# A change to a kernel

A Trainium2 kernel in raw Bass. Each change is traced through the code before it is run; then its result is given, and at the end why.

## The inputs

From the reference program:

~~~python
D_MODEL = 2048
BATCH = 1
SEQ = 256
DEPTH = 2
MIX_WIDTH = D_MODEL
HEAD_DIM = 128
ATTN_WIDTH = MIX_WIDTH // 2
N_HEADS = ATTN_WIDTH // HEAD_DIM
POOL_WIDTH = MIX_WIDTH - ATTN_WIDTH
POOL_WINDOWS = (2, 4, 8, 16)
N_POOL_GROUPS = len(POOL_WINDOWS)
POOL_GROUP = POOL_WIDTH // N_POOL_GROUPS
IN_WIDTH = 3 * ATTN_WIDTH + POOL_WIDTH
DILATED_CONFIGS = ((128, 1), (512, 4), (2048, 16))
Q_BLOCK = 64
ROPE_DIM = HEAD_DIM // 4
ROPE_THETA = 500000.0
D_FF = 4 * D_MODEL
EPS = 1e-6
NEG_BIG = -1e30
kernel_name = "hybrid_dilated_attn_multiscale_pool_encoder"
_drawn_inputs = setup_inputs
def setup_inputs(seed: int = 0) -> dict:
    key = jax.random.key(seed)
    ks = jax.random.split(key, 16)
    f32 = jnp.float32
    def gain(k, n):
        return 1.0 + 0.05 * jax.random.normal(k, (DEPTH, n), f32)
    x = jax.random.normal(ks[0], (BATCH, SEQ, D_MODEL), f32)
    positions = jnp.broadcast_to(jnp.arange(SEQ, dtype=jnp.int32), (BATCH, SEQ))
    return {
        "x": x,
        "positions": positions,
        "g_mix_pre": gain(ks[1], D_MODEL),
        "w_in": jax.random.normal(ks[2], (DEPTH, D_MODEL, IN_WIDTH), f32) * D_MODEL ** -0.5,
        "g_attn_out": gain(ks[3], ATTN_WIDTH),
        "w_pool": jax.random.normal(ks[4], (DEPTH, N_POOL_GROUPS, POOL_GROUP, POOL_GROUP), f32) * POOL_GROUP ** -0.5,
        "pool_scale": 1.0 + 0.1 * jax.random.normal(ks[5], (DEPTH, POOL_WIDTH), f32),
        "g_pool_out": gain(ks[6], POOL_WIDTH),
        "w_out": jax.random.normal(ks[7], (DEPTH, MIX_WIDTH, D_MODEL), f32) * MIX_WIDTH ** -0.5,
        "g_mix_post": gain(ks[8], D_MODEL),
        "g_ffn_pre": gain(ks[9], D_MODEL),
        "w_up": jax.random.normal(ks[10], (DEPTH, D_MODEL, D_FF), f32) * D_MODEL ** -0.5,
        "w_down": jax.random.normal(ks[11], (DEPTH, D_FF, D_MODEL), f32) * D_FF ** -0.5,
        "g_ffn_post": gain(ks[12], D_MODEL),
    }
def setup_inputs(seed=0):
    import zlib
    import numpy as np
    out = dict(_drawn_inputs(seed))
    spreads = {}
    factors = {}
    for name, (base, spread) in spreads.items():
        noise = np.random.default_rng([zlib.crc32(name.encode()), seed]).standard_normal(out[name].shape)
        drawn = base * np.exp(spread * noise) if base else spread * noise
        out[name] = __import__('jax').numpy.asarray(drawn.astype(out[name].dtype))
    for name, factor in factors.items():
        out[name] = (out[name] * factor).astype(out[name].dtype)
    return out
~~~

## The kernel

This version passes the check below. Parts that the changes do not touch are left out, as marked.

~~~python
import numpy as np
import concourse.bass as bass
from concourse import mybir
F32 = mybir.dt.float32
F32R = mybir.dt.float32r
I32 = mybir.dt.int32
ALU = mybir.AluOpType
ACT = mybir.ActivationFunctionType
AX = mybir.AxisListType
P = 128
D = 2048
SEQ = 256
DEPTH = 2
T = SEQ // P
HALF_W = D // 2
# ... lines 16 to 19 left out
ROPE = 32
# ... lines 21 to 23 left out
CH = 512
KT = D // P
PAIRS = 4
FF_GROUPS = D_FF // D
UNITS_A = 8
CHUNKS = D // CH
# ... lines 30 to 51 left out
G_MIX, G_FFN, G_ATTN, G_POOL, G_SCALE, G_LAYER = 0, 16, 32, 40, 48, 56
# ... lines 53 to 62 left out
RING = 2 * PAIRS
RAW = PAIRS
# ... lines 65 to 69 left out
def build(nc, x_in, positions, g_mix_pre, w_in, g_attn_out, w_pool, pool_scale, g_pool_out,
          w_out, g_mix_post, g_ffn_pre, w_up, w_down, g_ffn_post, out):
    top = [((nc.sbuf_base + 31) // 32) * 32]
    def region(nbytes):
        at = top[0]
# ... lines 75 to 77 left out
    def at(name, shape, dtype, offset):
        return nc.alloc_sbuf_tensor_at(name, shape, dtype, offset=offset)
# ... lines 80 to 82 left out
    raw = own("raw", [P, RAW, 2 * CH])
# ... lines 84 to 87 left out
    h_hi, h_lo = h_both[:, :, 0, :], h_both[:, :, 1, :]
# ... lines 89 to 99 left out
    u_sum = [at(f"u_sum{n}", [P, 2, wide_row], F32, r_u + 8 * wide_row * n) for n in range(2)]
    rstd_row = at("rstd_row", [P, SEQ], F32, r_u + 16 * wide_row)
    u_t = at("u_t", [P, 8, wide_row], F32, r_u + 16 * wide_row + 4 * SEQ)
    y_sq = at("y_sq", [P, 2, 2 * SEQ], F32, r_f + 4 * KT * SEQ)
    y_sum = at("y_sum", [P, 2 * SEQ], F32, r_f + 4 * KT * SEQ + 16 * SEQ)
    r_acc = region(4 * T * D)
    acc = at("acc", [P, T, D], F32, r_acc)
    pooled_t = at("pooled_t", [P, 2 * len(WINDOWS), SEQ], F32, r_acc)
    tmp_i = at("tmp_i", [P, T, SEQ], I32, r_acc + 4 * D)
    tmp = [at(f"tmp{n}", [P, T, SEQ], F32, r_acc + 4 * D + 2048 * (n + 1)) for n in range(3)]
    r_qkv = region(4 * 6 * T * CH)
# ... lines 111 to 116 stand in the diff
    xg = at("xg", [P, XG_SLOTS, CH], F32, r_xg)
    rope_tmp = at("rope_tmp", [P, 4, 4, 4, ROPE // 2], F32, r_xg)
    ident = own("ident", [P, P])
    bias = own("bias", [P, T, SEQ])
    over_count = own("over_count", [P, len(WINDOWS), SEQ])
    rows_mix = at("rows_mix", [2 * KT, P], F32, r_f)
    rows_others = at("rows_others", [5 * KT, P], F32, r_f + 4 * P)
    gains_d = own("gains_d", [P, 2, DEPTH + 1, KT])
    gains_half = own("gains_half", [P, 3, DEPTH + 1, KT // 2])
    gain = own("gain", [P, G_LAYER])
# ... lines 127 to 141 left out
    rt_i = own("rt_i", [P, T, ROPE // 2], I32)
    pos_f = own("pos_f", [P, T])
    freq = own("freq", [P, ROPE // 2])
    acc_pair = [nc.alloc_psum_tensor(f"acc_pair{t}", [P, 2, CH], F32) for t in range(T)]
    acc_bank = [pair[:, 0, :] for pair in acc_pair]
    s_bank = [pair[:, 1, :] for pair in acc_pair]
    t_bank = [nc.alloc_psum_tensor(f"t_bank{n}", [P, CH], F32) for n in range(2)]
    o_bank = nc.alloc_psum_tensor("o_bank", [P, CH], F32)
    ssa_bank = nc.alloc_psum_tensor("ssa_bank", [P, CH], F32)
    sem = nc.alloc_semaphore
# ... lines 152 to 159 stand in the diff
    hi_made, lo_made, w_used = sem("hi_made"), sem("lo_made"), sem("w_used")
    acc_done = sem("acc_done")
    acc_free = [sem(f"acc_free{t}") for t in range(T)]
    tb_done = [sem(f"tb_done{n}") for n in range(2)]
    tb_free = [sem(f"tb_free{n}") for n in range(2)]
    x_ready, xg_ready = sem("x_ready"), sem("xg_ready")
    st_hi, st_lo = sem("st_hi"), sem("st_lo")
    h_hi_made, h_lo_made = sem("h_hi_made"), sem("h_lo_made")
    sq_done, mean_ready, rstd_ready = sem("sq_done"), sem("mean_ready"), sem("rstd_ready")
    x_squared = sem("x_squared")
    post_ready, last_ready = sem("post_ready"), sem("last_ready")
    f_ready, fhi_made, flo_made = sem("f_ready"), sem("fhi_made"), sem("flo_made")
    setup_done, gains_turned, gains_ready, gain_ready = (sem("setup_done"), sem("gains_turned"),
                                                         sem("gains_ready"), sem("gain_ready"))
    ident_made, table_step, count_ready, bias_ready = (sem("ident_made"), sem("table_step"),
                                                      sem("count_ready"), sem("bias_ready"))
    angle_ready, rope_table_ready = sem("angle_ready"), sem("rope_table_ready")
    row_done, row_ready = sem("row_done"), sem("row_ready")
    u_step, pooled_ready, y_done = sem("u_step"), sem("pooled_ready"), sem("y_done")
    y_squared, y_hi_made, y_lo_made = sem("y_squared"), sem("y_hi_made"), sem("y_lo_made")
    y_summed, ssy_done = sem("y_summed"), sem("ssy_done")
    rope_step = sem("rope_step")
    s_done, score_ready, max_ready = sem("s_done"), sem("score_ready"), sem("max_ready")
    exp_done, rden_ready, prob_ready = sem("exp_done"), sem("rden_ready"), sem("prob_ready")
    o_done, o_squared, o_summed = sem("o_done"), sem("o_squared"), sem("o_summed")
    ssa_done = sem("ssa_done")
    def h_cols(t):
        return slice(t * P, (t + 1) * P)
    def c_cols(c):
        return slice(c * CH, (c + 1) * CH)
    ld = bass.ds
    def f_out(dst, u, t):
        return dst[:, ld(u * 4, 4), h_cols(t)]
    def f_part(dst, u, b):
        return dst[:, ld(u * 4 + 2 * b, 2), :]
    def h_pair(l, h, i):
        return 2 * (l * 16 + h * 8 + i)
    def result_stands(eng, t, result, hu):
        if t == 0:
            eng.wait_ge(acc_done, result + 1)
        else:
            eng.wait_ge(w_used, RING + PAIRS * hu + PAIRS)
    with nc.Block() as block:
# ... lines 203 to 211 stand in the diff
                                 src.rearrange("a (k p) c -> p (a k) c", p=P)
                                 ).then_inc(raw_loaded[p], 16)
            def load_unit(w, l, row, col, hu):
                load_half(w, l, row, col, hu)
                load_half(w, l, row + HALF_W, col, hu + 1)
            def load_post_row(g, l):
                src = g[ld(l, 1), :].to_broadcast([P, D])
                sp.dma_start(post_row[:, :], src).then_inc(post_row_loaded, 16)
            def load_group(l, g):
                hu = l * HU_LAYER + HU_F + g * HU_GROUP
                with sp.Fori(0, CHUNKS) as u:
# ... lines 223 to 230 stand in the diff
                sp.dma_start(rows_others[row:row + n, :], g.rearrange("l (k p) -> (l k) p", p=P)
                             ).then_inc(others_loaded, 16)
# ... lines 233 to 243 stand in the diff
                             w_pool[ld(l, 1)].rearrange("a g (c p) d -> p (a g c) d", p=P)
                             ).then_inc(pool_w_loaded, 16)
                load_unit(w_in, l, 0, 3 * HALF_W + CH, hu + 4)
                with sp.Fori(1, 6) as u:
                    load_unit(w_in, l, 0, u * CH, hu + 4 + u * 2)
                sp.wait_ge(post_ready, T_INIT + l * POST_LAYER)
                if l > 0:
                    sp.wait_ge(last_ready, l * LAST_LAYER)
                load_post_row(g_mix_post, l)
                with sp.Fori(0, CHUNKS) as c:
                    load_half(w_out, l, HALF_W, c * CH, hu + HU_B1 + c)
# ... lines 255 to 258 left out
                sp.wait_ge(post_ready, T_INIT + l * POST_LAYER + POST_LAYER // 2)
                sp.wait_ge(last_ready, l * LAST_LAYER + 1)
# ... lines 261 to 263 left out
            for t in range(T):
                for c in range(CHUNKS):
                    sp.wait_ge(x_ready, 16 * DEPTH + t * CHUNKS + c + 1)
                    sp.dma_start(out_rows[t][:, c_cols(c)], x[:, t, c_cols(c)]).then_inc(stored, 16)
            sp.wait_ge(stored, 16 * T * CHUNKS)
        @block.tensor
        def _(pe):
            def pair(t, p, hu, half, hi, lo, k0, bank, first, last, result):
                slot = half * PAIRS + p
                begin, end = first and p == 0, last and p == PAIRS - 1
                if begin:
                    pe.wait_ge(acc_free[t], result + 1)
                if t == 0:
                    pe.wait_ge(lo_made, hu * PAIRS + p + 1 + RAW)
                for k in range(2):
                    kt = k0 + 2 * p + k
                    xh, xl = hi[:, kt, h_cols(t)], lo[:, kt, h_cols(t)]
                    wh = w_hi[:, slot, c_cols(k)]
                    wl = w_lo[:, slot, c_cols(k)]
                    pe.matmul(bank[:, :], xh, wh, start=begin and k == 0, stop=False)
                    pe.matmul(bank[:, :], xh, wl, start=False, stop=False)
                    mm = pe.matmul(bank[:, :], xl, wh, start=False, stop=end and k == 1)
                if t == 1:
                    mm.then_inc(w_used, 1)
                elif end:
                    mm.then_inc(acc_done, 1)
            def unit(hu, result, hi, lo, before=None):
                for n in range(4):
                    t, half = n // 2, n % 2
                    for p in range(PAIRS):
                        if before is not None:
                            before(n, p)
                        pair(t, p, hu + half, half, hi, lo, 8 * half, acc_bank[t],
                             half == 0, half == 1, result)
            def turned_unit(hu, result, before=None):
                runs = (("high", (0, 1)), ("low", (0, 1, 2, 3)), ("high", (2, 3, 4, 5)),
                        ("low", (4, 5, 6, 7)), ("high", (6, 7)))
                for b in range(2):
                    pe.wait_ge(acc_free[b], result + 1)
                    reached = 0
                    for part, slots in runs:
                        for slot in slots:
                            half, p = slot // PAIRS, slot % PAIRS
                            again = slot < reached
                            if not again:
# ... lines 309 to 311 left out
                                if b == 0:
                                    pe.wait_ge(lo_made, (hu + half) * PAIRS + p + 1 + RAW)
                            for m in range(2):
                                for k in range(2):
                                    col = k * CH + (2 * b + m) * P
                                    x_both = h_both[:, 2 * slot + k, :, :]
                                    if part == "high":
                                        mm = pe.matmul(acc_pair[b][:, m, :],
# ... lines 320 to 323 left out
                                    else:
                                        mm = pe.matmul(acc_pair[b][:, m, 0:SEQ],
                                                       w_lo[:, slot, col:col + P],
                                                       x_both[:, 0, :], start=False, stop=False)
                            if b == 1 and again:
                                mm.then_inc(w_used, 1)
                    if b == 0:
                        mm.then_inc(acc_done, 1)
            def h_turns(l, h, which):
                for i in which:
                    t, c = i // CHUNKS, i % CHUNKS
                    pe.wait_ge(x_ready, l * 16 + 8 * h + i + 1)
                    if i >= 2:
                        pe.wait_ge(h_lo_made, h_pair(l, h, i - 1))
                    for j in range(4):
                        tr = pe.transpose(t_bank[i % 2][:, h_cols(j)],
                                          x[:, t, c * CH + j * P:c * CH + (j + 1) * P],
                                          ident[:, :])
                    tr.then_inc(tb_done[i % 2], 1)
            def h_first_unit(l, h):
                def before(n, p):
                    if (n, p) == (1, 2):
                        h_turns(l, h, (4, 5))
                    if (n, p) == (2, 1):
                        h_turns(l, h, (6, 7))
                    pe.wait_ge(h_lo_made, h_pair(l, h, 2 * n + p // 2) + p % 2 + 1)
                return before
# ... lines 351 to 379 stand in the diff
                        for t in range(T):
                            mm = pe.matmul(o_bank[:, h_cols(t)],
                                           rstd[:, COL_X1 + t:COL_X1 + t + 1].to_broadcast([P, P]),
                                           ident[:, :], start=True, stop=True)
                        mm.then_inc(row_done, 1)
                turned_unit(hu0 + 2, a0 + 1)
                turned_unit(hu0 + 4, a0 + 2, spread_rstd)
                with pe.Fori(3, 6) as u:
                    unit(hu0 + u * 2, a0 + u, h_hi, h_lo)
                def pool_out(g):
# ... lines 390 to 392 left out
                    for m in range(2):
                        for ct in range(2):
                            mm = pe.matmul(s_bank[g % 2][:, m * SEQ:(m + 1) * SEQ],
                                           w_pool_s[:, 2 * g + ct, m * P:(m + 1) * P],
                                           pooled_t[:, 2 * g + ct, :], start=ct == 0, stop=ct == 1)
                    mm.then_inc(y_done, 1)
                def sum_y():
                    pe.wait_ge(y_summed, l * 4 + 4)
                    for t in range(T):
                        for m in range(2):
                            mm = pe.matmul(ssa_bank[:, T + t:T + t + 1],
                                           y_sum[:, m * SEQ + t * P:m * SEQ + (t + 1) * P],
                                           ones[:, :], start=m == 0, stop=m == 1)
                    mm.then_inc(ssy_done, 1)
                def turn_qk(c):
                    if c == 0:
                        pe.wait_ge(rope_step, l * 12 + 12)
                    for e in range(2):
# ... lines 411 to 413 left out
                        for n, first_unit in enumerate((2, 4)):
                            for t in range(T):
                                tr = pe.transpose(
                                    t_bank[e][:, n * SEQ + t * P:n * SEQ + (t + 1) * P],
                                    proj[:, first_unit + h // 4, t, h_cols(h % 4)], ident[:, :])
                        tr.then_inc(tb_done[e], 1)
                def scores(c):
                    for e in range(2):
# ... lines 422 to 426 left out
                        for t in range(T):
                            mm = pe.matmul(s_bank[e][:, t * SEQ:(t + 1) * SEQ],
                                           qk_t[:, e, h_cols(t)], qk_t[:, e, SEQ:2 * SEQ],
                                           start=True, stop=True)
                        mm.then_inc(s_done, 1)
                def turn_probs(c):
                    for e in range(2):
                        pe.wait_ge(prob_ready, l * HEADS + 2 * c + e + 1)
                        pe.wait_ge(tb_free[e], l * 8 + 2 * c + 1)
                        for kt in range(T):
                            for t in range(T):
                                tr = pe.transpose(
                                    t_bank[e][:, kt * SEQ + t * P:kt * SEQ + (t + 1) * P],
                                    probs[:, e, t, h_cols(kt)], ident[:, :])
                        tr.then_inc(tb_done[e], 1)
                def mix_values(c):
# ... lines 443 to 448 left out
                    for e in range(2):
                        h = 2 * c + e
                        pe.wait_ge(tb_free[e], l * 8 + 2 * c + 2)
                        for kt in range(T):
                            mm = pe.matmul(o_bank[:, e * SEQ:(e + 1) * SEQ],
# ... lines 454 to 487 left out
                for c0 in range(0, CHUNKS, 2):
                    for t in range(T):
                        for c in (c0, c0 + 1):
                            for p in range(PAIRS):
# ... lines 492 to 498 left out
                                if (c, t, p) == (0, 0, 0):
                                    pe.wait_ge(o_summed, l * 4 + 4)
                                    for tt in range(T):
                                        for e in range(2):
                                            o = e * SEQ + tt * P
                                            mm = pe.matmul(ssa_bank[:, tt:tt + 1],
# ... lines 505 to 511 left out
                def turn_f(t):
                    pe.wait_ge(f_ready, l * 32 + t + 1)
                    for j in range(4):
                        tr = pe.transpose(t_bank[t][:, h_cols(j)], act_f[:, t, h_cols(j)],
                                          ident[:, :])
                    tr.then_inc(tb_done[t], 1)
                def group(g, first, last):
                    hu = hu0 + HU_F + g * HU_GROUP
                    r = a0 + ACC_F + g * (2 * CHUNKS)
                    if first:
                        h_before = h_first_unit(l, 1)
# ... lines 523 to 551 left out
        def _(act):
            def split_hi(hu, half, which=range(PAIRS)):
                for p in which:
                    act.wait_ge(raw_loaded[p], hu * 16 + 16)
                    act.wait_ge(w_used, hu * PAIRS + p + 1)
                    act.copy(w_hi[:, half * PAIRS + p, :], raw[:, p, :]).then_inc(hi_made, 1)
            def h_hi_pair(bank, g, dst):
                for n in range(2):
                    for j in (2 * n, 2 * n + 1):
                        hi = act.mul(dst[:, j, :], bank[:, h_cols(j)],
                                     gain[:, g + j:g + j + 1])
                    hi.then_inc(h_hi_made, 1)
            def stationary_hi(i, dst, slot, k):
                act.wait_ge(xg_ready, i + 1)
                act.copy(dst, xg[:, slot, :].rearrange("p (k n) -> p k n", k=k)).then_inc(st_hi, 1)
            def h_chunks(l, h, which):
                for i in which:
                    t, c = i // CHUNKS, i % CHUNKS
                    act.wait_ge(tb_done[i % 2], l * TB_LAYER + (0, TB_H2)[h] + i // 2 + 1)
                    h_hi_pair(t_bank[i % 2], (G_MIX, G_FFN)[h] + 4 * c,
                              h_hi[:, 4 * c:4 * c + 4, h_cols(t)])
# ... lines 573 to 579 stand in the diff
                                   accum_out=ss_x[:, t, c:c + 1]).then_inc(sq_done, 1)
            def activate(l, t):
                result_stands(act, t, l * ACC_LAYER + ACC_F, l * HU_LAYER + HU_F + 1)
                act.activation(act_f[:, t, :], acc_bank[t][:, :], ACT.Relu
                               ).then_inc(acc_free[t], 1)
                act.wait_ge(acc_free[t], 1 + l * ACC_LAYER + ACC_F + 1)
                act.activation(act_f[:, t, :], act_f[:, t, :], ACT.Square
                               ).then_inc(f_ready, 1)
            def h_first_unit(l, h, hu):
                split_hi(hu + 1, 1, (1, 2, 3))
                h_chunks(l, h, (4, 5))
                if h:
                    activate(l, 0)
                else:
                    h_squares(l, h, 0, (0, 1))
                h_chunks(l, h, (6, 7))
                if not h:
                    h_squares(l, h, 0, (2, 3))
            def take_proj(l, u, t):
                act.wait_ge(rstd_ready, T + l * RS_LAYER + RS_X1 + t + 1)
                result_stands(act, t, l * ACC_LAYER + u, l * HU_LAYER + u * 2 + 1)
                act.mul(proj_out(u, t), acc_bank[t][:, :], rstd[:, COL_X1 + t:COL_X1 + t + 1]
                        ).then_inc(acc_free[t], 1)
            def proj_out(u, t):
# ... lines 604 to 628 stand in the diff
                split_hi(hu0 + 3, 1)
                take_proj(l, 0, 1)
                split_hi(hu0 + 4, 0)
                split_hi(hu0 + 5, 1)
                act.wait_ge(row_done, l + 1)
                act.copy(rstd_row[:, :], o_bank[:, 0:SEQ]).then_inc(row_ready, 1)
                split_hi(hu0 + 6, 0)
                split_hi(hu0 + 7, 1)
                with act.Fori(3, 6) as u:
                    take_proj(l, u, 0)
# ... lines 639 to 647 left out
                def y_parts(g):
# ... lines 649 to 651 left out
                    for m in range(2):
                        col = G_SCALE + 2 * g + m
# ... lines 654 to 657 left out
                    for m in range(2):
                        col = G_POOL + 2 * g + m
# ... lines 660 to 670 left out
                def take_qk(c):
                    for e in range(2):
                        act.wait_ge(tb_done[e], l * TB_LAYER + TB_QK + 2 * c + 1)
                        act.copy(qk_t[:, e, :], t_bank[e][:, :]).then_inc(tb_free[e], 1)
# ... lines 675 to 689 left out
                def take_probs_t(c):
                    for e in range(2):
                        act.wait_ge(tb_done[e], l * TB_LAYER + TB_QK + 2 * c + 2)
# ... lines 693 to 800 left out
        def _(dve):
            def split_lo(hu, half, which=range(PAIRS)):
                for p in which:
                    dve.wait_ge(hi_made, hu * PAIRS + p + 1)
                    slot = half * PAIRS + p
                    dve.tensor_tensor(w_lo[:, slot, :], raw[:, p, :],
                                      w_hi[:, slot, :].bitcast(F32), ALU.subtract
                                      ).then_inc(lo_made, 1)
# ... lines 809 to 815 left out
            def mean(col, src):
                dve.tensor_scalar(src, src, 1.0 / D, EPS, ALU.mult, ALU.add,
                                  accum_out=mean_sq[:, col:col + 1]).then_inc(mean_ready, 1)
            def add_posts(l, h, which):
                for i in which:
                    t, c = i // CHUNKS, i % CHUNKS
                    col = (COL_POST2, COL_POST1)[h] + t
# ... lines 823 to 833 left out
                    dve.scalar_tensor_tensor(x[:, t, c_cols(c)], part,
                                             rstd[:, col:col + 1], x[:, t, c_cols(c)],
                                             ALU.mult, ALU.add).then_inc(x_ready, 1)
            def last_gain(l, h, t, result):
                c = CHUNKS - 1
                dve.wait_ge(post_row_loaded, l * 32 + 16 * (2 - h))
                dve.wait_ge(acc_free[t], 1 + result + 1)
                dve.tensor_tensor(xg[:, POST_SLOT[h, t, c], :], acc[:, t, c_cols(c)],
                                  post_row[:, c_cols(c)], ALU.mult).then_inc(last_ready, 1)
            def h_chunks(l, h, which):
                for i in which:
                    t, c = i // CHUNKS, i % CHUNKS
                    g = (G_MIX, G_FFN)[h] + 4 * c
                    for n in range(2):
                        dve.wait_ge(h_hi_made, h_pair(l, h, i) + 2)
                        for j in (2 * n, 2 * n + 1):
                            lo = dve.scalar_tensor_tensor(
                                h_lo[:, 4 * c + j, h_cols(t)], t_bank[i % 2][:, h_cols(j)],
                                gain[:, g + j:g + j + 1],
                                h_hi[:, 4 * c + j, h_cols(t)].bitcast(F32),
                                ALU.mult, ALU.subtract)
# ... lines 855 to 861 stand in the diff
                    dve.scalar_tensor_tensor(xg[:, c % 2, :], part, 1.0, part, ALU.mult, ALU.mult,
                                             accum_out=ss_x[:, 1, c:c + 1]).then_inc(x_squared, 1)
            def mean_x(l, h, t):
                if h or t == 0:
                    dve.wait_ge(sq_done, l * SQ_LAYER + (0, SQ_H2)[h] + 4 + 4 * t)
                else:
                    dve.wait_ge(x_squared, (l + 1) * CHUNKS)
                mean((COL_X1, COL_X2)[h] + t, ss_x[:, t, :])
            def h_first_unit(l, h, hu, late=True):
                if late and h:
                    split_lo(hu + 1, 1, (1,))
                    add_posts(l, h, (4, 5))
                elif late:
                    add_posts(l, h, (4,))
                    split_lo(hu + 1, 1, (1,))
                    h_chunks(l, h, (3,))
                    add_posts(l, h, (5,))
                split_lo(hu + 1, 1, (2, 3))
                if late:
                    add_posts(l, h, (6, 7))
                h_chunks(l, h, range(4, 8))
                if not h:
                    mean_x(l, h, 0)
            dve.sem_inc(lo_made, RAW)
            dve.memset(ones[:, :], 1.0).then_inc(ones_made, 1)
            dve.memset(rstd[:, :], 1.0).then_inc(setup_done, 1)
            dve.memset(gains_d[:, :, DEPTH, :], 0.0).then_inc(setup_done, 1)
            dve.memset(gains_half[:, :, DEPTH, :], 0.0).then_inc(setup_done, 1)
            dve.wait_ge(gains_turned, 1)
            dve.tensor_copy(gain[:, G_MIX:G_MIX + KT], s_bank[0][:, 0:KT]).then_inc(gain_ready, 1)
# ... lines 892 to 933 stand in the diff
                xg0 = l * XG_LAYER
# ... lines 935 to 945 stand in the diff
                    steps[0] += 1
                    ins.then_inc(u_step, 1)
                    dve.wait_ge(u_step, steps[0])
                def turned_u(pos, b):
                    g = 2 * (pos - 1) + b
                    result_stands(dve, b, a0 + pos, hu0 + 2 * pos + 1)
                    dve.tensor_reduce(u_t[:, 2 * g:2 * g + 2, EDGE:EDGE + SEQ],
                                      acc_pair[b][:, :, :].rearrange("p k (s n) -> p k n s", s=2),
                                      AX.X, ALU.add).then_inc(acc_free[b], 1)
                def pool_rows(g):
                    u = u_t[:, 2 * g:2 * g + 2, :]
                    inner = u[:, :, EDGE:EDGE + SEQ]
                    dve.wait_ge(acc_free[g % 2], 1 + a0 + 1 + g // 2 + 1)
# ... lines 959 to 961 left out
                    lo, hi, now = 0, wide_row, u
                    for n in range(g + 1):
                        near, far = ((1, 0), (1, 1), (2, 2), (4, 4))[n]
                        lo, hi = lo + near, hi - far
# ... lines 966 to 973 left out
                    dve.tensor_tensor(part, part, inner, ALU.subtract).then_inc(pooled_ready, 1)
# ... lines 975 to 992 left out
                for t in range(T):
                    dve.wait_ge(acc_free[t], 1 + a0 + 6)
# ... lines 995 to 1001 left out
                    for n, (a, b) in enumerate(((x1, cs), (x2, sn), (x2, cs), (x1, sn))):
                        dve.tensor_tensor(rope_tmp[:, n], a, b, ALU.mult).then_inc(rope_step, 1)
# ... lines 1004 to 1009 left out
                def y_rest(g):
                    dve.wait_ge(y_hi_made, l * 4 + g + 1)
                    for m in range(2):
                        col = G_POOL + 2 * g + m
                        lo = dve.scalar_tensor_tensor(
# ... lines 1015 to 1203 left out
        def _(pool):
# ... lines 1205 to 1208 left out
            def h_first_unit(l, h):
                root(l, (RS_X1, RS_X2)[h], (COL_X1, COL_X2)[h])
                root(l, (RS_X1, RS_X2)[h] + 1, (COL_X1, COL_X2)[h] + 1)
# ... lines 1212 to 1241 left out
            def rope_tables():
                ang, theta_c, r, turns, p1, p2 = (a[:, :, :] for a in rt)
                q = rt_i[:, :, :]
                half = ROPE // 2
# ... lines 1246 to 1313 left out
            def count_rows():
                for n, w in enumerate(WINDOWS):
                    h = w // 2
                    row = over_count[:, n, :]
# ... lines 1318 to 1369 left out
~~~

## The check

Each version is built for the chip and then run in the instruction-level simulator with its race detector on. The run must end, and the outputs must be finite and agree with the reference within bounds. A version can fail by a data race, a semaphore race, a deadlock, NaN or inf, wrong values, a read of memory that it has not written, or a refusal by the build. The simulator fills memory that was never written with NaN and refuses most reads of bytes that still belong to an earlier tile.

## Change 1, to the kernel above

~~~diff
--- before.py
+++ after.py
@@ -111,6 +111,7 @@
     assert r_qkv == r_acc + 4 * T * D
     proj = at("proj", [P, UNITS_A, T, CH], F32, r_acc + 4 * D)
     junk = at("junk", [P, CH], F32, r_qkv + 4 * T * CH)
+    h_f = at("h_f", [P, T, 4, P], F32, r_qkv + 8 * T * CH)
     act_f = at("act_f", [P, T, CH], F32, r_qkv)
     post_row = own("post_row", [P, D])
     r_xg = region(4 * XG_SLOTS * CH)
@@ -152,8 +153,9 @@
     gains_loaded, others_loaded, pos_loaded = (sem("gains_loaded"), sem("others_loaded"),
                                                sem("pos_loaded"))
     ones_made, warm_done = sem("ones_made"), sem("warm_done")
-    x_loaded = [sem(f"x_loaded{n}") for n in range(3)]
+    x_loaded = [sem(f"x_loaded{n}") for n in range(2 * CHUNKS)]
     raw_loaded = [sem(f"raw_loaded{p}") for p in range(RAW)]
+    raw_used, h_f_ready = sem("raw_used"), sem("h_f_ready")
     pool_w_loaded = sem("pool_w_loaded")
     post_row_loaded = sem("post_row_loaded")
     stored = sem("stored")
@@ -203,9 +205,11 @@
         @block.sync
         def _(sp):
             x_rows = x_in[0].rearrange("(t p) d -> t p d", p=P)
-            sp.dma_start(x[:, 0, 0:D // 2], x_rows[0][:, 0:D // 2]).then_inc(x_loaded[0], 16)
-            def load_half(w, l, row, col, hu):
-                for p in range(PAIRS):
+            def load_x(t, c):
+                sp.dma_start(x[:, t, c_cols(c)], x_rows[t][:, c_cols(c)]
+                             ).then_inc(x_loaded[t * CHUNKS + c], 16)
+            def load_half(w, l, row, col, hu, which=range(PAIRS)):
+                for p in which:
                     sp.wait_ge(lo_made, hu * PAIRS + p + 1)
                     src = w[ld(l, 1), ld(row + p * 2 * P, 2 * P), ld(col, CH)]
                     sp.dma_start(raw[:, p, :].rearrange("p (k c) -> p k c", k=2),
@@ -223,8 +227,19 @@
                     load_unit(w_up, l, 0, g * D + u * CH, hu + u * 2)
                 with sp.Fori(0, CHUNKS) as c:
                     load_unit(w_down, l, g * D, c * CH, hu + 2 * CHUNKS + c * 2)
-            load_half(w_in, 0, 0, 0, 0)
-            sp.dma_start(x[:, 1, :], x_rows[1]).then_inc(x_loaded[2], 16)
+            load_x(0, 0)
+            load_half(w_in, 0, 0, 0, 0, (0,))
+            load_x(1, 0)
+            load_half(w_in, 0, 0, 0, 0, (1,))
+            load_x(0, 1)
+            load_half(w_in, 0, 0, 0, 0, (2,))
+            load_x(1, 1)
+            load_half(w_in, 0, 0, 0, 0, (3,))
+            for c in (2, 3):
+                for t in range(T):
+                    load_x(t, c)
+            sp.wait_ge(raw_used, 1)
+            load_half(w_in, 0, HALF_W, 0, 1, (0, 1))
             row = 0
             for g in (g_ffn_pre, g_attn_out, g_pool_out, pool_scale):
                 n = DEPTH * g.shape[1] // P
@@ -233,11 +248,11 @@
                 row += n
             sp.dma_start(pos_i[:, :], positions[0].rearrange("(t p) -> p t", p=P),
                          allow_slow_non_contiguous=True).then_inc(pos_loaded, 16)
+            load_half(w_in, 0, HALF_W, 0, 1, (2, 3))
             for l in range(DEPTH):
                 hu = l * HU_LAYER
                 if l > 0:
-                    load_half(w_in, l, 0, 0, hu)
-                load_half(w_in, l, HALF_W, 0, hu + 1)
+                    load_unit(w_in, l, 0, 0, hu)
                 load_unit(w_in, l, 0, 3 * HALF_W, hu + 2)
                 sp.wait_ge(acc_done, l * ACC_LAYER + 1)
                 sp.dma_start(w_pool_s[:, :, :],
@@ -351,29 +366,68 @@
             pe.sem_inc(w_used, RING)
             for n in range(2):
                 pe.sem_inc(acc_free[n], 1)
+            def idle_turns(n):
+                for j in range(n):
+                    pe.transpose(o_bank[:, h_cols(j % 4)], ident[:, :], ident[:, :])
             pe.wait_ge(ident_made, 2)
+            idle_turns(10)
             pe.wait_ge(gains_loaded, 16)
             pe.transpose(s_bank[0][:, 0:2 * KT], rows_mix[:, :], ident[0:2 * KT, 0:2 * KT]
                          ).then_inc(gains_turned, 1)
-            h_turns(0, 0, (0, 1))
+            def x_turn(t, c):
+                pe.wait_ge(x_loaded[t * CHUNKS + c], 16)
+                if c == 1:
+                    pe.wait_ge(h_f_ready, t + 1)
+                elif c > 1:
+                    pe.wait_ge(h_lo_made, 2 * (2 * (c - 1) + t) + 2)
+                for j in range(4):
+                    tr = pe.transpose(t_bank[t][:, h_cols(j)],
+                                      x[:, t, c * CH + j * P:c * CH + (j + 1) * P], ident[:, :])
+                tr.then_inc(tb_done[t], 1)
             def others_turn():
                 pe.wait_ge(others_loaded, 16 * 4)
                 pe.transpose(s_bank[1][:, 0:5 * KT], rows_others[:, :], ident[0:5 * KT, 0:5 * KT]
                              ).then_inc(gains_turned, 1)
+            def first_slot(t, k):
+                mm = pe.matmul(acc_bank[t][:, :], h_f[:, t, k, :], raw[:, 0, c_cols(k)],
+                               start=k == 0, stop=False)
+                if (t, k) == (1, 1):
+                    mm.then_inc(raw_used, 1)
+            def first_pair(t, s):
+                half, p = s // PAIRS, s % PAIRS
+                pe.wait_ge(h_lo_made, 2 * (2 * (s // 2) + t) + s % 2 + 1)
+                pair(t, p, half, half, h_hi, h_lo, 8 * half, acc_bank[t], False, s == RING - 1, 0)
+            x_turn(0, 0)
+            idle_turns(6)
+            for t in range(T):
+                pe.wait_ge(acc_free[t], 1)
+            pe.wait_ge(raw_loaded[0], 16)
+            pe.wait_ge(h_f_ready, 1)
+            first_slot(0, 0)
+            x_turn(1, 0)
+            first_slot(0, 1)
+            pe.wait_ge(h_f_ready, 2)
+            first_slot(1, 0)
+            first_slot(1, 1)
+            pe.sem_inc(w_used, 1)
+            first_pair(0, 1)
+            x_turn(0, 1)
+            first_pair(1, 1)
+            x_turn(1, 1)
+            for c in range(1, CHUNKS):
+                if c == 3:
+                    others_turn()
+                for t in range(T):
+                    first_pair(t, 2 * c)
+                    first_pair(t, 2 * c + 1)
+                    if c < CHUNKS - 1:
+                        x_turn(t, c + 1)
             for l in range(DEPTH):
                 hu0 = l * HU_LAYER
                 a0 = l * ACC_LAYER
                 xg0 = XG_SLOTS + l * XG_LAYER
-                h_before = h_first_unit(l, 0)
-                def first_before(n, p):
-                    if (n, p) in ((0, 1), (0, 2)):
-                        if l < 1:
-                            h_turns(0, 0, (p + 1,))
-                    if (n, p) == (1, 3):
-                        if l < 1:
-                            others_turn()
-                    h_before(n, p)
-                unit(hu0, a0, h_hi, h_lo, first_before)
+                if l > 0:
+                    unit(hu0, a0, h_hi, h_lo, h_first_unit(l, 0))
                 def spread_rstd(n, p):
                     if (n, p) == (0, 2):
                         pe.wait_ge(rstd_ready, T + l * RS_LAYER + RS_X1 + T)
@@ -573,7 +627,10 @@
             def h_squares(l, h, t, which=range(CHUNKS)):
                 for c in which:
                     i = t * CHUNKS + c
-                    act.wait_ge(x_ready, l * 16 + 8 * h + i + 1)
+                    if l or h:
+                        act.wait_ge(x_ready, l * 16 + 8 * h + i + 1)
+                    else:
+                        act.wait_ge(x_loaded[i], 16)
                     if h or i:
                         act.wait_ge(sq_done, l * SQ_LAYER + (0, SQ_H2)[h] + i)
                     act.activation(junk[:, :], x[:, t, c_cols(c)], ACT.Square,
@@ -604,25 +661,42 @@
                 if isinstance(u, int):
                     return proj[:, max(u, 2), t, :]
                 return proj[:, ld(u, 1), t, :].rearrange("p a c -> p (a c)")
-            x_rows = x_in[0].rearrange("(t p) d -> t p d", p=P)
+            def h_first(t):
+                act.wait_ge(h_f_ready, t + 1)
+                act.copy(h_hi[:, 0:4, h_cols(t)], h_f[:, t, :, :]).then_inc(h_hi_made, 2)
+            def h_chunk(t, c):
+                act.wait_ge(tb_done[t], c + 1)
+                h_hi_pair(t_bank[t], G_MIX + 4 * c, h_hi[:, 4 * c:4 * c + 4, h_cols(t)])
             act.dma_start(rows_mix[:, :], g_mix_pre.rearrange("l (k p) -> (l k) p", p=P)
                           ).then_inc(gains_loaded, 16)
-            act.dma_start(x[:, 0, D // 2:], x_rows[0][:, D // 2:]).then_inc(x_loaded[1], 16)
             act.wait_ge(ones_made, 1)
             act.copy(warm[:, :], ones[:, :]).then_inc(warm_done, 1)
+            act.sem_inc(hi_made, 1)
+            h_first(0)
+            split_hi(0, 0, (1,))
+            h_first(1)
+            split_hi(0, 0, (2,))
             act.wait_ge(gain_ready, 1)
-            h_chunks(0, 0, (0,))
-            split_hi(0, 0, (0,))
-            h_chunks(0, 0, (1,))
-            split_hi(0, 0, (1, 2, 3))
-            h_chunks(0, 0, (2,))
+            h_chunk(0, 1)
+            split_hi(0, 0, (3,))
+            h_chunk(1, 1)
+            h_squares(0, 0, 0, (0,))
             split_hi(1, 1, (0,))
-            h_chunks(0, 0, (3,))
+            h_chunk(0, 2)
+            split_hi(1, 1, (1,))
+            h_chunk(1, 2)
+            h_squares(0, 0, 0, (1, 2))
+            split_hi(1, 1, (2,))
+            h_chunk(0, 3)
+            split_hi(1, 1, (3,))
+            h_chunk(1, 3)
+            h_squares(0, 0, 0, (3,))
             for l in range(DEPTH):
                 hu0 = l * HU_LAYER
                 a0 = l * ACC_LAYER
                 xg0 = l * XG_LAYER
-                h_first_unit(l, 0, hu0)
+                if l > 0:
+                    h_first_unit(l, 0, hu0)
                 split_hi(hu0 + 2, 0, (0, 1))
                 take_proj(l, 0, 0)
                 split_hi(hu0 + 2, 0, (2, 3))
@@ -855,7 +929,10 @@
                         lo.then_inc(h_lo_made, 1)
             def squares(l, which):
                 for c in which:
-                    dve.wait_ge(x_ready, l * 16 + CHUNKS + c + 1)
+                    if l:
+                        dve.wait_ge(x_ready, l * 16 + CHUNKS + c + 1)
+                    else:
+                        dve.wait_ge(x_loaded[CHUNKS + c], 16)
                     if l or c > 1:
                         dve.wait_ge(x_squared, l * CHUNKS + c - 1)
                     part = x[:, 1, c_cols(c)]
@@ -892,42 +969,75 @@
             dve.tensor_copy(gains_d[:, 0, 0:DEPTH, :],
                             s_bank[0][:, 0:2 * KT].rearrange("p (l k) -> p l k", l=DEPTH)
                             ).then_inc(gains_ready, 1)
-            dve.wait_ge(x_loaded[0], 16)
-            dve.sem_inc(x_ready, 2)
             dve.wait_ge(gain_ready, 1)
-            dve.wait_ge(x_loaded[1], 16)
-            dve.sem_inc(x_ready, 2)
-            h_chunks(0, 0, (0,))
-            split_lo(0, 0, (0,))
-            h_chunks(0, 0, (1,))
-            split_lo(0, 0, (1, 2, 3))
-            h_chunks(0, 0, (2,))
+            def h_first(t):
+                dve.wait_ge(tb_done[t], 1)
+                dve.tensor_tensor(h_f[:, t, :, :],
+                                  t_bank[t][:, :].rearrange("p (k n) -> p k n", k=4),
+                                  gain[:, G_MIX:G_MIX + 4, None].to_broadcast([P, 4, P]), ALU.mult
+                                  ).then_inc(h_f_ready, 1)
+            def h_first_lo(t):
+                dve.wait_ge(h_hi_made, 2 * t + 2)
+                dve.tensor_tensor(h_lo[:, 0:4, h_cols(t)], h_f[:, t, :, :],
+                                  h_hi[:, 0:4, h_cols(t)].bitcast(F32), ALU.subtract
+                                  ).then_inc(h_lo_made, 2)
+            def h_chunk(t, c):
+                for n in range(2):
+                    dve.wait_ge(h_hi_made, 2 * (2 * c + t) + n + 1)
+                    for j in (2 * n, 2 * n + 1):
+                        g = G_MIX + 4 * c + j
+                        lo = dve.scalar_tensor_tensor(
+                            h_lo[:, 4 * c + j, h_cols(t)], t_bank[t][:, h_cols(j)],
+                            gain[:, g:g + 1], h_hi[:, 4 * c + j, h_cols(t)].bitcast(F32),
+                            ALU.mult, ALU.subtract)
+                    lo.then_inc(h_lo_made, 1)
+            h_first(0)
+            dve.sem_inc(lo_made, 1)
+            h_first_lo(0)
+            h_first(1)
+            split_lo(0, 0, (1,))
+            h_first_lo(1)
+            split_lo(0, 0, (2,))
+            h_chunk(0, 1)
+            split_lo(0, 0, (3,))
+            h_chunk(1, 1)
+            squares(0, (0,))
             split_lo(1, 1, (0,))
-            h_chunks(0, 0, (3,))
+            h_chunk(0, 2)
             split_lo(1, 1, (1,))
-            dve.wait_ge(x_loaded[2], 16)
-            dve.sem_inc(x_ready, 4)
-            h_first_unit(0, 0, 0, False)
-            dve.wait_ge(gains_turned, 2)
-            half = KT // 2
-            for at_col, n, src in ((G_FFN, KT, 0), (G_ATTN, half, 2 * KT)):
-                dve.tensor_copy(gain[:, at_col:at_col + n], s_bank[1][:, src:src + n]
-                                ).then_inc(gain_ready, 1)
-            dve.tensor_copy(gains_d[:, 1, 0:DEPTH, :],
-                            s_bank[1][:, 0:2 * KT].rearrange("p (l k) -> p l k", l=DEPTH)
-                            ).then_inc(gains_ready, 1)
-            def half_rows(n):
-                return s_bank[1][:, (2 + n) * KT:(3 + n) * KT].rearrange("p (l k) -> p l k", l=DEPTH)
-            for n in (0, 2):
-                dve.tensor_copy(gains_half[:, n, 0:DEPTH, :], half_rows(n)).then_inc(gains_ready, 1)
-            dve.wait_ge(gains_ready, 4)
-            dve.tensor_tensor(gains_half[:, 1, 0:DEPTH, :], half_rows(1),
-                              gains_half[:, 2, 0:DEPTH, :], ALU.mult).then_inc(gains_ready, 1)
-            dve.wait_ge(gains_ready, 5)
-            dve.tensor_copy(gain[:, G_POOL:G_LAYER].rearrange("p (y k) -> p y k", y=2),
-                            gains_half[:, 1:3, 0, :]).then_inc(gain_ready, 1)
-            dve.wait_ge(gain_ready, 4)
-            dve.wait_ge(setup_done, 3)
+            h_chunk(1, 2)
+            squares(0, (1, 2))
+            split_lo(1, 1, (2,))
+            h_chunk(0, 3)
+            split_lo(1, 1, (3,))
+            h_chunk(1, 3)
+            squares(0, (3,))
+            mean_x(0, 0, 0)
+            mean_x(0, 0, 1)
+            for n in range(2 * CHUNKS):
+                dve.wait_ge(x_loaded[n], 16)
+            dve.sem_inc(x_ready, 2 * CHUNKS)
+            def other_gains():
+                dve.wait_ge(gains_turned, 2)
+                half = KT // 2
+                for at_col, n, src in ((G_FFN, KT, 0), (G_ATTN, half, 2 * KT)):
+                    dve.tensor_copy(gain[:, at_col:at_col + n], s_bank[1][:, src:src + n]
+                                    ).then_inc(gain_ready, 1)
+                dve.tensor_copy(gains_d[:, 1, 0:DEPTH, :],
+                                s_bank[1][:, 0:2 * KT].rearrange("p (l k) -> p l k", l=DEPTH)
+                                ).then_inc(gains_ready, 1)
+                def half_rows(n):
+                    return s_bank[1][:, (2 + n) * KT:(3 + n) * KT].rearrange("p (l k) -> p l k", l=DEPTH)
+                for n in (0, 2):
+                    dve.tensor_copy(gains_half[:, n, 0:DEPTH, :], half_rows(n)).then_inc(gains_ready, 1)
+                dve.wait_ge(gains_ready, 4)
+                dve.tensor_tensor(gains_half[:, 1, 0:DEPTH, :], half_rows(1),
+                                  gains_half[:, 2, 0:DEPTH, :], ALU.mult).then_inc(gains_ready, 1)
+                dve.wait_ge(gains_ready, 5)
+                dve.tensor_copy(gain[:, G_POOL:G_LAYER].rearrange("p (y k) -> p y k", y=2),
+                                gains_half[:, 1:3, 0, :]).then_inc(gain_ready, 1)
+                dve.wait_ge(gain_ready, 4)
+                dve.wait_ge(setup_done, 3)
             for l in range(DEPTH):
                 hu0 = l * HU_LAYER
                 a0 = l * ACC_LAYER
@@ -935,11 +1045,16 @@
                 if l > 0:
                     h_first_unit(l, 0, hu0)
                 split_lo(hu0 + 2, 0)
-                squares(l, (0, 1))
+                if l > 0:
+                    squares(l, (0, 1))
+                else:
+                    other_gains()
                 split_lo(hu0 + 3, 1, (0,))
-                squares(l, (2, 3))
+                if l > 0:
+                    squares(l, (2, 3))
                 split_lo(hu0 + 3, 1, (1,))
-                mean_x(l, 0, 1)
+                if l > 0:
+                    mean_x(l, 0, 1)
                 split_lo(hu0 + 3, 1, (2, 3))
                 steps = [l * 20]
                 def u_do(ins):
~~~

### Trace

1. Hunks in order.
   - Memory: `h_f` is placed at r_qkv+8192. `x_loaded` grows to 8, and `raw_used` and `h_f_ready` are new.
   - SP: x arrives in eight chunks mixed with hu 0 pieces. A `raw_used` wait precedes hu 1 pieces 0 and 1, and pieces 2 and 3 follow the small loads. Layer 0 no longer loads hu 1 in the loop.
   - PE: idle transposes go into `o_bank`. `x_turn`, `first_slot` (h_f times raw) and `first_pair` replace layer 0's `unit`.
   - ACT: squares wait on `x_loaded`. `h_first` and `h_chunk` are added, with `sem_inc(hi_made, 1)`.
   - DVE: the same pieces, `sem_inc(lo_made, 1)`, early squares and means, and `x_ready` += 8. `other_gains` moves behind `split_lo(hu0 + 2, 0)`.

2. Space of `h_f`. It takes 2*4*128*4 = 4096 bytes, from r_qkv+8192 to +12288. The region is 24576 long. `junk` ends at r_qkv+6144 and `act_f` at +4096. `tmp` ends at r_acc+16384 = r_qkv. Only `proj` unit 4 shares the bytes. It is written by `take_proj(l, 4, t)` after `acc_done` has passed result 4, long after PE has waited for `h_lo_made`. No overlap is live.

3. SP and the raw slots. The hu 0 waits need `lo_made` 1..4, and `dve.sem_inc(lo_made, RAW)` gives 4. Piece 0 of hu 1 needs 5, given by a bare DVE `sem_inc`. Could it overwrite raw[0] under the PE reads? `sp.wait_ge(raw_used, 1)` is met by `first_slot(1, 1)`, k=1. The Trainium skill states that matmuls complete in program order, so all four reads are finished. Piece 1 needs 6, from `split_lo(0, 0, (1,))`, which also follows the ACT read. Closed.

4. The replaced counts. `hi_made`: the bare inc gives 1 and the copy of slot 1 gives 2, which is what `split_lo` slot 1 awaits. `lo_made`: 4+1 = 5, then 6 for slot 1, and `pair` waits 0+1+1+4 = 6. `w_used`: 8, 9 by the bare inc, 10 for slot 1, and 16 for slot 7, while `result_stands` with hu 1 wants 8+4+4 = 16. The bare inc may precede the matmuls' completion, but the 9 only frees w_hi slot 0, which unit 0 never reads. The later increments come from later matmuls in order.

5. Who makes the operands of `first_slot`? `h_f` columns k=0,1 are blocks 0 and 1 of x, scaled, and raw[0] halves are rows 0..127 and 128..255. PE waits for `h_f_ready` 1 and 2 and `raw_loaded[0]` 16. `start=k == 0` clears each accumulator bank once, and all `first_pair` calls use first=False. s=7 gives last=True and p=3, so `acc_done` reaches 1. The numbers fit.

6. Half-chunk counters. `h_first` gives `h_hi_made` 2 and 4. Chunk (c=1, t=0) gives 5 and 6, (1,1) gives 7 and 8, and (3,1) ends at 16, which is the old total. `first_pair(0, 2)` waits 2*(2+0)+0+1 = 5, and `first_pair(1, 7)` waits 2*(6+1)+1+1 = 16. `x_turn(0, 2)` waits 2*2+2 = 6, and `x_turn(1, 3)` waits 2*5+2 = 12. Each means that DVE, and before it ACT, has left that bank. `x_turn(t, 1)` waits `h_f_ready` t+1, the only reader being DVE. An engine increment of 2 is unusual: the Trainium skill says compute semaphores go by 1. Whether the builder objects is not shown.

7. Can the queues lock? PE `x_turn(0, 2)` follows `first_pair(0, 3)`, needing `lo_made` 8, which DVE produces before `h_chunk(0, 2)`. `x_turn(0, 3)` follows slots 4 and 5, needing 9 and 10. DVE makes 10 between `h_chunk(0, 2)` and `h_chunk(1, 2)`, and makes 12 after `h_chunk(0, 3)`. `others_turn` at c=3 needs 64, loaded after hu 1 pieces 0 and 1, whose counts 5 and 6 come early. ACT has the same order. No cycle.

8. `other_gains` reads `s_bank[1]`, which is acc_pair[1] column 1. Could `turned_unit(hu0 + 2)` write it first? At b=0 it writes acc_pair[0] only, and its slots 4..7 wait `lo_made` 3*4+p+1+4. DVE issues those splits after `other_gains`, and b=1 comes after them. `s_bank[0]` was read before any split. Closed by the hu 3 waits.

9. Squares, means and x. `squares(0, ...)` waits `x_loaded[4+c]`, and slot reuse at c=2 waits `x_squared` 1. `mean_x` waits `sq_done` 4 and `x_squared` 4. `x_ready` becomes 8 only after all eight loads, so the next `add_posts` makes 9 as before. The idle transposes in `o_bank` precede `row_done` on the same queue.

10. ACT and DVE on one t_bank. ACT `h_hi_pair` reads `bank[:, h_cols(j)]` for j=0,1, increments, then reads j=2,3. The new DVE `h_chunk` waits `h_hi_made, 2 * (2 * c + t) + n + 1`. For c=1, t=0, n=0 that is 5, reached when ACT has finished j=1. DVE may then read t_bank[0] columns 0..255 while ACT reads columns 256..511 of the same 2 KiB bank, on the same 128 partitions. Does anything hold ACT back? Between its two halves there is no wait at all. Does anything hold DVE? Only count 5. The older `h_chunks` waits `h_pair(l, h, i) + 2` for both n, so DVE starts after ACT has left the bank.

11. Is read against read a conflict? The Trainium skill says two engines on one bank and quadrant at once raise PSUM_COLLISION, reads against reads and disjoint columns included. The same gap recurs for c=2 and 3 and both t. At c=1, t=0, DVE may be late behind `split_lo(0, 0, (2,))`. Later chunks wait for `x_turn`, so both engines can stand ready and the overlap is real.

12. Weighing. Counts, raw reuse, the s_bank move and queue order hold. The increment by 2 is a small build risk. The unordered same-bank reads in `h_chunk` are permitted on every layer-0 chunk from c=1, and likely in time. The forecast is a PSUM bank conflict; the remaining doubt is whether the detector reports two reads.

Verdict before the run: it fails with a data race (chance of passing: 35 in 100).

### Result

The version failed with a data race.

~~~text
PsumBankConflict: PSUM bank conflict (core 0): DVE READ(t_bank0) and the earlier Activation READ(t_bank0) both use PSUM bank 4, partitions 0-31, and nothing orders them: the earlier instruction is Activation instruction #10 and engine DVE is only synchronized with Activation instructions through #8.
Prior Instruction I-7777 : ACT Activation out=[dt.float32r@h_both_53_set+3584:[[8192, 128], [1, 128]]] in=[dt.float32@t_bank0_set+384:[[512, 128], [1, 128]], 0, dt.float32@gain_88_set+7:[[56, 128], [1, 1]], 0] func=ActivationFunctionType.Identity  update:S[h_hi_made]++1
Current Instruction I-10133 : DVE TensorScalarPtr wait:S[h_hi_made]>=5 out=[dt.float32r@h_both_53_set+2304:[[8192, 128], [1, 128]]] in=[dt.float32@t_bank0_set:[[512, 128], [1, 128]], dt.float32@gain_88_set+4:[[56, 128], [1, 1]], dt.float32@h_both_53_set+2048:[[8192, 128], [1, 128]]] op0=AluOpType.mult reverse0=False op1=AluOpType.subtract reverse1=False apply_transpose=False is_tensor_scalar_addr=False is_scalar_tensor_tensor=True is_tensor_tensor_scan=False negate_second_output=False 
~~~

## Trying a fix

Step 10 found it: the DVE wait h_hi_made>=5 lets the t_bank0 read (I-10133) start beside the Activation read from column 384 (I-7777, ACT #10). Count 6 covers #10, so both halves of each chunk must wait for the chunk's second ACT increment.

~~~diff
--- before.py
+++ after.py
@@ -984,5 +984,5 @@
             def h_chunk(t, c):
                 for n in range(2):
-                    dve.wait_ge(h_hi_made, 2 * (2 * c + t) + n + 1)
+                    dve.wait_ge(h_hi_made, 2 * (2 * c + t) + 2)
                     for j in (2 * n, 2 * n + 1):
                         g = G_MIX + 4 * c + j
~~~

The count 2 * (2 * c + t) + 2 comes from the last ACT read of the chunk, and the next ACT read of that bank needs a later transpose. All six layer-0 chunks use this line. ACT waits for no DVE half inside h_hi_pair, so no cycle arises, and the totals stay 16. The remaining risk is a second fault that this early stop hid, in the moved squares, means or gains. Chance of passing: 80 in 100.

The patched version passed the check.

The run confirms that the patched version passes the check; it was not run on a chip. The patch cures the fault and gives up only the overlap of DVE's first half with ACT's second half; the wait for n=1 had this count already. "All six layer-0 chunks" is inexact: layer 0 has eight ahead of the loop, of which `h_chunk` takes the six with c=1 to 3 and `h_first` the other two. No further place needs mending.

## Why change 1 failed

The deciding rule is the one that step 11 names: a ScalarE read and a VectorE read of one bank and quadrant collide when they overlap. Before the change, DVE's `h_chunks` waited for both ACT increments in either half. Colliding reads on the chip mostly return wrong data, so a chip would be harmed when they overlap; that was not run.

The trace in hindsight. The forecast was right, and by the real cause. Step 10 decided it by counting the wait at c=1, t=0, n=0, and step 11 supplied the rule for reads at disjoint columns. The message settles the doubt in step 12, whether the detector reports two reads. The patched version keeps `.then_inc(h_hi_made, 2)` and passes, which settles for build and simulator the doubt in step 6. Step 11's remark that both engines can stand ready is a timing guess; the report needs only the missing order.

To carry over. When a wait on a shared PSUM bank is loosened from a whole chunk to half of one, check whether the producer of the count still reads or writes that bank in the same 32-partition quadrant: disjoint columns and read-only access do not make two engines safe there.
